# A change to a kernel

A Trainium2 kernel in Tile. Each change is traced through the code before it is run; then its result is given, and at the end why.

## The inputs

From the reference program:

~~~python
D_MODEL = 1024
BATCH = 1
SEQ = 256
DEPTH = 2
HEAD_DIM = 64
ROPE_THETA = 10000.0
NORM_EPS = 1e-6
D_FF = 4 * D_MODEL
Q_BLOCK = 128
A_HEADS = D_MODEL // (2 * HEAD_DIM)
IDX_HEADS = 4
DSA_TOPK = 256
B_HEADS = D_MODEL // (2 * HEAD_DIM)
B_KV_GROUPS = 2
CMP_BLOCK = 32
CMP_STRIDE = 16
CMP_HIDDEN = 256
SLC_BLOCK = 64
SLC_TOPN = 16
WINDOW = 512
C_HEADS = D_MODEL // (2 * HEAD_DIM)
EVEN_SPLITS = (A_HEADS * HEAD_DIM, HEAD_DIM, HEAD_DIM, IDX_HEADS * HEAD_DIM, HEAD_DIM, IDX_HEADS, B_HEADS * HEAD_DIM, 6 * B_KV_GROUPS * HEAD_DIM, 3 * B_HEADS)
EVEN_IN = sum(EVEN_SPLITS)
EVEN_MIX = (A_HEADS + B_HEADS) * HEAD_DIM
ODD_MIX = C_HEADS * 2 * HEAD_DIM
ODD_IN = 3 * ODD_MIX
N_MIXERS = 2
N_POOL_LAYERS = (DEPTH + 1) // 2
N_MOBA_LAYERS = DEPTH // 2
POOL_WINDOWS = (2, 4, 8, 16)
N_POOL_GROUPS = len(POOL_WINDOWS)
POOL_GROUP = D_MODEL // N_POOL_GROUPS
N_HEADS = D_MODEL // HEAD_DIM
MOBA_BLOCK = 256
MOBA_TOPK = 3
Q_CHUNK = 128
NUM_BUCKETS = 32
EPS = 1e-6
def setup_inputs(seed=0):
    out = dict(first_inputs(seed))
    for name, value in second_inputs(seed + 1).items():
        if name != "x":
            out[name + "_2"] = value
    return out
def setup_inputs(seed=0):
    import zlib
    import numpy as np
    out = dict(_drawn_inputs(seed))
    spreads = {}
    factors = {'even_cmp_pe': 8.0,
     'odd_lambda': 8.0,
     'norm_mix_2': 8.0,
     'norm_mlp_2': 4.654,
     'pool_scale_2': 4.25,
     'norm_final_2': 7.892,
     'rel_bias_2': 4.937}
    for name, (base, spread) in spreads.items():
        noise = np.random.default_rng([zlib.crc32(name.encode()), seed]).standard_normal(out[name].shape)
        drawn = base * np.exp(spread * noise) if base else spread * noise
        out[name] = jnp.asarray(drawn.astype(out[name].dtype))
    for name, factor in factors.items():
        out[name] = (out[name] * factor).astype(out[name].dtype)
    return out
~~~

## The kernel

This version passes the check below. Parts that the changes do not touch are left out, as marked.

~~~python
import math
from collections import deque
from contextlib import ExitStack
import concourse.bass as bass
import concourse.tile as tile
from concourse import mybir
from concourse._compat import with_exitstack
F32 = mybir.dt.float32
F32R = mybir.dt.float32r
BF16 = mybir.dt.bfloat16
I32 = mybir.dt.int32
AF = mybir.ActivationFunctionType
ALU = mybir.AluOpType
AX = mybir.AxisListType
D = 1024
T = 256
NK = 8
EPS = 1e-6
NEG = -1e30
LAMBDA_INIT = 0.8 - 0.6 * math.exp(-0.3)
C0_W = 476
K_ID, K_C, K_S, K_CM, K_M2, K_DG, K_BM = 0, 128, 256, 384, 414, 798, 926
K_END = 934
V_MIX0, V_MIX1, V_MLP0, V_MLP1, V_FIN, V_MIX0B, V_MIX1B, V_MLP0B, V_MLP1B, V_PS, V_FINB = range(11)
PIECE, PIECE_ATT, RAW_RING, WP_RING = 1024, 512, 4, 3
AHEAD = 2
SUMS_AT, ROWS_AT, HID_AT, HOOK_AT = 8, 4, 10, 8
F_TOPK = 2.4
F_NSA, F_DSA = (0.45, 0.45), (0.7, 0.7)
F_DIFF0, F_DIFF1 = (0.7, 0.7), (0.6, 0.6)
F_MOBA0, F_MOBA1 = (0.8, 0.8), (0.6, 0.6)
class Background:
    def __init__(self):
        self.q = []
    def add(self, gen, front=False):
        e = [gen, 0.0]
        self.q.insert(0 if front else len(self.q), e)
        return e
    def elapse(self, us):
        for e in self.q:
            e[1] -= us
    def step(self):
        e = next((e for e in self.q if e[1] <= 0), None)
        if e is None:
            e = min(self.q, key=lambda e: e[1])
            self.elapse(e[1])
        e[1] = 0.0
        try:
            v = next(e[0])
        except StopIteration:
            self.q = [o for o in self.q if o is not e]
            return 0.0
        if v < 0:
            e[1] = -v
            return 0.0
        self.elapse(v)
        e[1] = 0.0
        return v
    def fill(self, us):
        while us > 0 and self.q:
            us -= self.step()
    def finish(self, e=None):
        while self.q if e is None else any(o is e for o in self.q):
            self.step()
@with_exitstack
def two_blocks_kernel(ctx: ExitStack, tc: tile.TileContext, A, out):
    nc = tc.nc
    ctx.enter_context(tc.manual_schedule())
    pool = lambda name, bufs, **k: ctx.enter_context(tc.tile_pool(name=name, bufs=bufs, **k))
    const = pool("const", 1)
    big = pool("big", 1)
    rawp = pool("rawp", RAW_RING)
    wp = pool("wp", WP_RING)
    gp = pool("gp", 2)
    work = pool("work", 15)
    small = pool("small", 4)
    PS = bass.MemoryType.PSUM
    acc_p = pool("acc_p", 4, space=PS)
    mm_p = pool("mm_p", 2, space=PS)
    tp_p = pool("tp_p", 1, space=PS)
    pv_p = pool("pv_p", 1, space=PS)
    dram = pool("dram", 1, space=bass.MemoryType.DRAM)
    V, S, G, PE = nc.vector, nc.scalar, nc.gpsimd, nc.tensor
    bg = Background()
    fill = bg.fill
    def act(o, i, func=AF.Copy, **k):
        S.activation(o, i, func, **k)
    def tt(o, a, b, op, eng=None):
        (eng or V).tensor_tensor(o, a, b, op=op)
    def stt(o, a, s, b, op0, op1, **k):
        V.scalar_tensor_tensor(o, a, s, b, op0=op0, op1=op1, **k)
    def ts(o, a, s0, s1, op0, op1=None):
        if op1 is None:
            V.tensor_scalar(o, a, s0, None, op0=op0)
        else:
            V.tensor_scalar(o, a, s0, s1, op0=op0, op1=op1)
    def w2k(dt=F32, n=512, name="w2k"):
        return work.tile([128, n], dt, tag="w2k", name=name)
    def sm(n, tag, bufs=4):
        return small.tile([128, n], F32, tag=tag, bufs=bufs, name=tag)
    def att(n, name, dt=F32):
        return big.tile([128, n], dt, tag=name, name=name)
    def mm(ps, a, b, start, stop):
        PE.matmul(ps, a, b, start=start, stop=stop, skip_group_check=True)
    def mm3(ps, a, b, first, last):
        mm(ps, a[0], b[0], first, False)
        mm(ps, a[0], b[1], False, False)
        mm(ps, a[1], b[0], False, last)
    x = big.tile([128, NK, T], F32, name="x")
    xh = big.tile([128, NK, T + 2], F32R, name="xh")
    xl = big.tile([128, NK, T + 2], F32R, name="xl")
    vecs = const.tile([128, 11, 8], F32, name="vecs")
    kc = const.tile([128, K_END], F32, name="kc")
# ... lines 114 to 117 left out
    ones = const.tile([128, 128], F32, name="ones")
    ident16 = const.tile([128, 128], BF16, name="ident16")
    diag16 = const.tile([128, 128], BF16, name="diag16")
    pet = const.tile([128, 2, 16], F32, name="pet")
    w2t = const.tile([128, 2, 2, 64], F32, name="w2t")
    subg = const.tile([128, 1], F32, name="subg")
    bmod = const.tile([128, 96], F32, name="bmod")
    ccol = const.tile([128, 8], F32, name="ccol")
    cact = const.tile([128, D], F32, name="cact")
    mod = const.tile([128, 96], F32, name="mod")
    items = []
    def want(key, ap, n=2048):
        items.append((key, ap, n))
    for c, n in ((0, C0_W), (1, 512), (3, 256), (None, 0), (2, 512), (4, 512)):
        if c is None:
# ... lines 133 to 139 left out
    def want_mlp(name, up, down, o):
        for s in range(16 + AHEAD):
            if s < 16:
                want((name, "u", s), up[o + s])
            if s >= AHEAD:
                want((name, "d", s - AHEAD), down[o + s - AHEAD])
# ... lines 146 to 164 left out
    class Weights:
        def __init__(self):
            self.raw, self.hl = {}, {}
            self.cur = -1
            self.i = self.o = 0
            self.lows = deque()
            self.size = PIECE
        def load(self, i):
            if i < len(items):
                _, ap, n = items[i]
                self.raw[i] = rawp.tile([128, 2048], F32, tag="raw", name="raw")
                nc.sync.dma_start(self.raw[i][:, :n], ap)
        def high(self):
# ... lines 178 to 183 left out
            if o == 0:
                self.hl[i] = (wp.tile([128, 2048], F32R, tag="whi", name="whi"),
                              wp.tile([128, 2048], F32R, tag="wlo", name="wlo"))
            act(self.hl[i][0][:, o:e], self.raw[i][:, o:e])
            self.lows.append((i, o, e))
            self.i, self.o = (i + 1, 0) if e == n else (i, e)
        def low(self):
            i, o, e = self.lows.popleft()
            hi, lo = self.hl[i]
            tt(lo[:, o:e], self.raw[i][:, o:e], hi[:, o:e].bitcast(F32), ALU.subtract)
            if e == items[i][2]:
                del self.raw[i]
                self.load(i + RAW_RING)
        def piece(self):
            self.high()
            if len(self.lows) > 1:
                self.low()
        def progress(self, frac):
            t = self.cur + WP_RING - 1
            while self.i < len(items) and (self.i < t or (self.i == t and self.o < frac * items[t][2])):
                self.piece()
            if frac == 1.0:
                while self.lows:
                    self.low()
        def get(self, *key):
            self.cur += 1
            assert items[self.cur][0] == key, (items[self.cur][0], key)
            while self.i <= self.cur:
                self.high()
            while self.lows and self.lows[0][0] <= self.cur:
                self.low()
            self.hl.pop(self.cur - 1, None)
            if self.raw.pop(self.cur - 1, None) is not None:
                self.load(self.cur - 1 + RAW_RING)
            n = items[self.cur][2]
            if key[0] == "w1":
                return self.raw[self.cur]
            return [t[:, :n] for t in self.hl[self.cur]]
    W = Weights()
    class Modulation:
        def __init__(self):
            self.t, self.n = {}, 0
        def load(self, i):
            if i < 96:
                self.t[i] = gp.tile([128, D], F32, tag="graw", name="graw")
                nc.sync.dma_start(self.t[i], A["w_mod"][i])
        def start(self):
            self.load(0)
            self.load(1)
            t = sm(8, "silu", 1)
            act(t, ccol, AF.Exp, scale=-1.0)
            yield -1.0
            ts(t, t, 1.0, None, ALU.add)
            V.reciprocal(t, t)
            tt(t, t, ccol, ALU.mult)
            for h in range(2):
                dg = diag(t[:, 4 * h:4 * h + 4], 4)
                yield -1.5
                rw = as_rows(dg)
                yield 0.9
                act(cact[:, h * 512:(h + 1) * 512], rw)
        def step(self):
            i = self.n
            if i < 96:
                self.n += 1
                raw = self.t.pop(i)
                stt(raw, raw, 1.0, cact, ALU.mult, ALU.mult, accum_out=mod[:, i:i + 1])
                self.load(i + 2)
    M = Modulation()
    def scaled_split(k, g):
        scaled_high(k, g)
        scaled_low(k, g)
    def scaled_high(k, g):
        act(xh[:, k, :T], x[:, k, :], AF.Copy, scale=g)
    def scaled_low(k, g):
        stt(xl[:, k, :T], x[:, k, :], g, xh[:, k, :T].bitcast(F32), ALU.mult, ALU.subtract)
    def rsqrt(ss, n, scale):
        v = sm(8, "rs_v")[:, :n]
        ts(v, ss, scale, EPS, ALU.mult, ALU.add)
        return rsqrt_of(v, n)
    def rsqrt_of(v, n):
        t = sm(8, "rs_t")[:, :n]
        y = sm(8, "rs_y")[:, :n]
        ts(t.bitcast(I32), v.bitcast(I32), 1, None, ALU.logical_shift_right)
        ts(y.bitcast(I32), t.bitcast(I32), -1.0, float(0x5f3759df), ALU.mult, ALU.add)
        ts(v, v, -0.5, None, ALU.mult)
        for _ in range(3):
            tt(t, y, y, ALU.mult)
            tt(t, t, v, ALU.mult)
            stt(y, t, 1.5, y, ALU.add, ALU.mult)
        return y
    def diag(r, n):
        dg = w2k(name="dg")[:, :n * 128]
        tt(dg.rearrange("p (a t) -> p a t", a=n), ident[:, None, :].to_broadcast([128, n, 128]),
           r[:, :, None].to_broadcast([128, n, 128]), ALU.mult)
        return dg
    def ps_tile(p, name):
        return p.tile([128, 512], F32, tag={acc_p: "acc", mm_p: "mm", tp_p: "tp", pv_p: "pv"}[p], name=name)
    def as_rows(dg, p=tp_p):
        n = dg.shape[1]
        ps = ps_tile(p, "rw")
        mm(ps[:, :n], ones, dg, True, True)
        return ps[:, :n]
    def pair(j):
        return x[:, 2 * j:2 * j + 2, :].rearrange("p a t -> p (a t)")
    class Stats:
        def __init__(self, w=None, p=tp_p):
            self.ps, self.w, self.sq, self.p = None, w, {}, p
            self.m = 1 if w is None else w.shape[2]
        def square(self, j):
            self.sq[j] = w2k(name="sq")
            act(self.sq[j], pair(j), AF.Square)
            if j in (1, 2) and self.w is None:
                tt(self.sq[0], self.sq[0], self.sq.pop(j), ALU.add, G)
        def sum(self, j):
            if j not in self.sq:
                return
            sq = self.sq.pop(j)
            if self.ps is None:
                self.ps = ps_tile(self.p, "ss")
            m = self.m
            for i in range(2):
                wk = ones[:, 0:1] if self.w is None else self.w[:, 2 * j + i, :]
                for b in range(2):
                    mm(self.ps[:, b * m:(b + 1) * m], sq[:, i * T + b * 128:i * T + (b + 1) * 128], wk,
                       j == 0 and i == 0 and b == 0, j == 3 and i == 1)
        def sums(self):
            for j in range(4):
                self.sum(j)
        def cols(self):
            return self.ps[:, :2 * self.m]
        def rstd(self, name):
            y = small.tile([128, 2], F32, tag=name, bufs=1, name=name)
            V.tensor_copy(y, rsqrt(self.cols(), 2, 1.0 / D))
            return y
    def run(gen, at=None):
        n = 0
        while True:
            try:
                next(gen)
            except StopIteration as e:
                return e.value
            n += 1
            if at and n in at:
                at[n]()
    def g_tok(key, w):
        ps = [acc_p.tile([128, 512], F32, tag="acc", name="pj") for _ in range(2)]
        for it in range(2):
            hi, lo = (t.rearrange("p (k n) -> p k n", k=4) for t in W.get(*key, it))
            for kk in range(4):
                k = 4 * it + kk
                for b in range(2):
                    sl = slice(b * 128, (b + 1) * 128)
                    mm3(ps[b][:, :w], (xh[:, k, sl], xl[:, k, sl]), (hi[:, kk, :], lo[:, kk, :]),
                        k == 0, k == NK - 1)
                    W.progress((2 * kk + b + 1) / 8)
                    yield 0.65 * w / 512
        return ps
# ... lines 342 to 358 left out
    class Gather:
        def __init__(self, n):
            self.n, self.i = n, 0
            self.ps = None
        def gen(self, key, parts):
            hi, lo = (t.rearrange("p (k m n) -> p k m n", k=2, m=8) for t in W.get(*key))
            if self.ps is None:
                self.ps = [acc_p.tile([128, 512], F32, tag="acc", name="dn") for _ in range(4)]
# ... lines 367 to 375 left out
    def shifted(ps, rb, scale, o):
        t = w2k(name="sc")
        bias = sm(2, "bias")
        for m in range(2):
            sl = slice(m * T, (m + 1) * T)
            tt(t[:, sl], ps[m][:, :T], rb, ALU.mult)
            ts(bias[:, m:m + 1], ps[m][:, T:T + 1], scale or 1.0, None, ALU.mult)
        for m in range(2):
            sl = slice(m * T, (m + 1) * T)
            act(o[:, sl], t[:, sl], AF.Identity if scale else AF.Relu, bias=bias[:, m:m + 1], scale=scale or 1.0)
    def mlp(name, st, shift, hook=lambda s, part: None):
        g = Gather(16)
        parts, R = {}, {}
        W.size = PIECE
        def sums():
            st.sums()
            R["dg"] = diag(rsqrt(st.cols(), 2, 1.0 / D), 2)
        def rows():
            rb = R["rb"] = att(T, "rb")
            V.tensor_copy(rb, as_rows(R["dg"], acc_p))
            hidden(0)
        def hidden(s):
            ps = P.pop(s)
            r = w2k(name="r")
            if shift:
                shifted(ps, R["rb"], None, r)
            else:
                stt(r.rearrange("p (a t) -> p a t", a=2), ps.rearrange("p (a t) -> p a t", a=2), 0.0, b2(R["rb"]),
                    ALU.max, ALU.mult)
            hh = w2k(F32R, name="hh")
            act(hh, r, AF.Square)
            act(r, r, AF.Square)
            parts[s] = (hh, r)
        def lower(s):
            hh, r = parts[s]
            hl = w2k(F32R, name="hl")
            tt(hl, r, hh.bitcast(F32), ALU.subtract)
            parts[s] = [(hh[:, i * T:(i + 1) * T], hl[:, i * T:(i + 1) * T]) for i in range(2)]
        P = {}
# ... lines 415 to 431 left out
        W.size = PIECE_ATT
        return g
    def b2(r):
        return r[:, None, :].to_broadcast([128, 2, T])
    def rope(ps, c0, nh, Ct, St, o):
        v = ps[:, c0:c0 + nh * 64].rearrange("p (h d) -> p h d", d=64)
        t1 = w2k(name="t1")[:, :nh * 64].rearrange("p (h d) -> p h d", d=64)
        t2 = w2k(name="t2")[:, :nh * 64].rearrange("p (h d) -> p h d", d=64)
        tt(t1, v, Ct[:, None, :].to_broadcast([128, nh, 64]), ALU.mult)
        tt(t2[:, :, 0:32], v[:, :, 32:64], St[:, None, 0:32].to_broadcast([128, nh, 32]), ALU.mult)
        tt(t2[:, :, 32:64], v[:, :, 0:32], St[:, None, 32:64].to_broadcast([128, nh, 32]), ALU.mult)
        tt(o.rearrange("p (h d) -> p h d", d=64), t1, t2, ALU.add, G)
    def transposes(srcs, dst):
        for i in range(0, len(srcs), 2):
            n = min(2, len(srcs) - i)
            ps = tp_p.tile([128, 512], F32, tag="tp", name="tps")
            for j in range(n):
                for b in range(2):
                    PE.transpose(ps[:, j * T + b * 128:j * T + (b + 1) * 128], srcs[i + j][b], ident)
            act(dst[:, i * T:(i + n) * T], ps[:, :n * T])
    def scale_p(p, r):
        ts(p[:, 0:256], p[:, 0:256], r[:, 1:2], None, ALU.mult)
        ts(p[:, 256:384], p[:, 256:384], r[:, 0:1], None, ALU.mult)
    class Unit:
        def __init__(self, q, k, biases=None, tb=None, norm=None, fin=None, vec_evac=False):
            self.q, self.k, self.biases, self.tb, self.norm, self.fin = q, k, biases, tb, norm, fin
            self.vec_evac = vec_evac
        def scores(self):
            ps = mm_p.tile([128, 512], F32, tag="mm", name="sc")
            msk = self.biases is not None
            mm(ps[:, 0:256], self.q[:, 128:256], self.k, True, not msk)
            mm(ps[:, 256:384], self.q[:, 0:128], self.k[:, 0:128], False, not msk)
            if msk:
                (b1, c1), b0 = self.biases
                mm(ps[:, c1:256], ident16, b1, False, True)
                mm(ps[:, 256:384], ident16, b0, False, True)
            self.ps = ps
        def top(self):
            ps = self.ps
            nm = self.nm = sm(2, "nm")
            if self.tb is None:
                src = ps
                V.tensor_reduce(nm[:, 1:2], ps[:, 0:256], AX.X, ALU.max, negate=True)
                V.tensor_reduce(nm[:, 0:1], ps[:, 256:384], AX.X, ALU.max, negate=True)
            else:
                src = w2k(name="lg")
# ... lines 478 to 484 left out
        def exp(self):
            src, nm = self.src, self.nm
            self.p = w2k(name="p")
            self.l = sm(2, "l")
            act(self.p[:, 0:256], src[:, 0:256], AF.Exp, bias=nm[:, 1:2], accum_out=self.l[:, 1:2])
            act(self.p[:, 256:384], src[:, 256:384], AF.Exp, bias=nm[:, 0:1], accum_out=self.l[:, 0:1])
        def normalise(self):
            r = sm(2, "r")
            V.reciprocal(r, self.l)
            if self.norm is None:
                scale_p(self.p, r)
            else:
                self.p = self.norm(self.p, r)
        def transpose(self):
            self.tps = None
            if self.p is not None:
                p = self.p
                ps = self.tps = tp_p.tile([128, 512], F32, tag="tp", name="pT")
                PE.transpose(ps[:, 0:128], p[:, 256:384], ident)
                PE.transpose(ps[:, 128:256], p[:, 0:128], ident)
                PE.transpose(ps[:, 256:384], p[:, 128:256], ident)
        def evac(self):
            if self.tps is not None:
                self.pT = w2k(name="pTs")
                if self.vec_evac:
                    V.tensor_copy(self.pT[:, 0:384], self.tps[:, 0:384])
                else:
                    act(self.pT[:, 0:384], self.tps[:, 0:384])
    post = deque()
    def attend(units, f1, f2):
        n = len(units)
        for i in range(n + 3):
            if i < n:
                units[i].scores()
                bg.elapse(0.75)
            fill(f1)
            if 2 <= i < n + 2:
                units[i - 2].transpose()
                bg.elapse(0.35)
            if i < n:
                units[i].top()
            if 2 <= i < n + 2:
                units[i - 2].evac()
            if i < n:
                units[i].exp()
            if 1 <= i <= n:
                units[i - 1].normalise()
            if post:
                post.popleft()()
            if i >= 3 and units[i - 3].fin:
                units[i - 3].fin(units[i - 3])
                bg.elapse(0.7)
            fill(f2)
        while post:
            post.popleft()()
            fill(f1 + f2)
    def pv_pair(ps, pTs, vs, first, last):
        for i in range(2):
            mm(ps[64 * i:64 * i + 64, 0:T], vs[i][0], pTs[i][:, 0:256], first, False)
        for i in range(2):
            mm(ps[64 * i:64 * i + 64, 128:256], vs[i][1], pTs[i][:, 256:384], False, last)
    def o_split(ps, oh, ol):
        act(oh, ps)
        tt(ol, ps, oh.bitcast(F32), ALU.subtract)
        return oh, ol
    def o_tiles():
        return [big.tile([128, 4, T], F32R, tag=t, name=t) for t in ("opA", "opB")]
    half_rows = [slice(64 * g, 64 * g + 64) for g in range(2)]
    causal = ((diag16, 128), diag16)
    dup = lambda t, c: t[:, None, c:c + 64].to_broadcast([128, 2, 64])
    def tok_tabs(r):
        tabs = small.tile([128, 4, 2, 64], F32, tag="tabs", bufs=1, name="tabs")
        for b in range(2):
            for i, (t, f) in enumerate(((ropeC, 1.0), (ropeS, 1.0), (ropeC, 0.125), (ropeS, 0.125))):
                ts(tabs[:, i, b, :], t[:, b, :], r[:, b:b + 1], f, ALU.mult, ALU.mult)
        return tabs
    def rope8(ps, tabs, t0):
        ro = []
        for b in range(2):
            o = w2k(name="ro")
            rope(ps[b], 0, 8, tabs[:, t0, b, :], tabs[:, t0 + 1, b, :], o)
            ro.append(o)
        return lambda n0, n1: [[ro[b][:, 128 * i:128 * i + 128] for b in range(2)] for i in range(n0, n1)]
    G.memset(ones, 1.0)
# ... lines 569 to 571 left out
    W.raw[0] = rawp.tile([128, 2048], F32, tag="raw", name="raw")
# ... lines 573 to 586 left out
    W.size = C0_W
# ... lines 588 to 593 left out
    W.size = PIECE
# ... lines 595 to 597 left out
    opA, opB = o_tiles()
    l0 = att(1152, "z")
    ka, ki, ks, kw = (l0[:, 256 * i:256 * i + 256] for i in range(4))
    va = l0[:, 1024:1152].rearrange("p (b d) -> p b d", b=2)
    wi = small.tile([128, 2, 4], F32, tag="wi", bufs=1, name="wi")
    gate = small.tile([128, 2, 24], F32, tag="gate", bufs=1, name="gate")
    gv = gate.rearrange("p b (h c) -> p b h c", c=3)
    qi = att(512, "dq1")
    qb = att(1024, "dq0")
    qa = att(1024, "dk0")
    vsw = att(512, "dv0").rearrange("p (b d) -> p b d", b=2)
    L = {}
    def g_turned(ps, t0, dst, flag):
        t = rope8(ps, L["tabs"], t0)
        yield -5.0
        for i in range(2):
            transposes(t(2 * i, 2 * i + 2), dst[i])
            yield 0.44
        L[flag] = True
    halves_of = lambda t: (t[:, 0:512], t[:, 512:1024])
    def g_main():
        ps = yield from g_tok(("c", 1), 512)
        bg.add(g_turned(ps, 0, (qi, l0[:, 512:1024]), "qi"), True)
        ps = yield from g_tok(("c", 3), 256)
        for b in range(2):
            act(vsw[:, b, :], ps[b][:, 0:256], AF.Copy, scale=L["rt"][:, b:b + 1])
        while not L.get("X"):
            yield -0.3
        hps = acc_p.tile([128, 512], F32, tag="acc", name="hps")
        for c in range(2):
            X = L["X"][c]
            for it in range(2):
                w1 = W.get("w1", c, it)
                for kk in range(8):
                    k = 8 * it + kk
                    sl = slice(kk * 256, (kk + 1) * 256)
                    xs = slice(k * 30, k * 30 + 30)
                    mm(hps[0:30, c * 256:(c + 1) * 256], X[:, xs], w1[:, sl], c == 0 and k == 0, k == 15)
                    W.progress((kk + 1) / 8)
                    yield 0.24
        L["cmp"] = bg.add(g_cmp(hps), True)
        ps = yield from g_tok(("c", 2), 512)
        bg.add(g_turned(ps, 2, halves_of(qb), "qb"), True)
        ps = yield from g_tok(("c", 4), 512)
        bg.add(g_turned(ps, 2, halves_of(qa), "qa"), True)
    def g_prep():
        yield -2.5
        kik = work.tile([128, 512], F32, tag="w2k", name="kik")
        for b in range(2):
            for i in range(2):
                act(kik[:, (2 * i + b) * 128:(2 * i + b + 1) * 128].rearrange("p (a d) -> p a d", a=2),
                    dup(L["kcr"][b], 128 + 64 * i))
        dds = []
        for c, src in ((0, L["kcr"]), (1, L["vct"])):
            dd = work.tile([128, 512], F32, tag="w2k", name="dd")
            dds.append(dd)
            for b in range(2):
                for g in range(2):
                    act(dd[:, (2 * b + g) * 128:(2 * b + g + 1) * 128].rearrange("p (a d) -> p a d", a=2),
                        dup(src[b], 64 * g))
        yield -1.0
        transposes([[kik[:, 256:384], kik[:, 384:512]], [kik[:, 0:128], kik[:, 128:256]]], l0[:, 0:512])
        yield 0.44
        L["ki"] = True
        Xs = []
        for c in range(2):
            dd = dds[c]
            ps = tp_p.tile([128, 512], F32, tag="tp", name="cps")
            for g in range(2):
                for b in range(2):
                    PE.transpose(ps[:, g * T + b * 128:g * T + (b + 1) * 128],
                                 dd[:, (2 * b + g) * 128:(2 * b + g + 1) * 128], ident)
            X = work.tile([128, 16, 2, 15], F32, tag="w2k", name="X")
            for par in range(2):
                rows = half_rows[par]
                for g in range(2):
                    base = ps[rows, g * T + par:g * T + par + 1]
                    src_ap = bass.AP(tensor=base.tensor, offset=base.offset, ap=[base.ap[0], [2, 16], [16, 15]])
                    tt(X[rows, :, g, :], src_ap, pet[rows, c, :, None].to_broadcast([64, 16, 15]), ALU.add)
            Xs.append(X.rearrange("p k g n -> p (k g n)"))
            yield 0.44
        L["X"] = Xs
    def g_cmp(hps):
        hsb = w2k(name="hsb")
        act(hsb[0:30, :], hps[0:30, :])
        yield -1.0
        htp = tp_p.tile([128, 512], F32, tag="tp", name="htp")
# ... lines 685 to 703 left out
        cps = tp_p.tile([128, 512], F32, tag="tp", name="cps2")
        for g in range(2):
            for f in range(2):
                mm(cps[half_rows[g], 0:15], w2t[:, 0, f, :], hx[:, 32 * f + 15 * g:32 * f + 15 * g + 15],
                   f == 0, f == 1)
        kct = small.tile([128, 16], F32, tag="kct", bufs=1, name="kct")
        V.tensor_copy(kct[:, 0:15], cps[:, 0:15])
        vps = tp_p.tile([128, 512], F32, tag="tp", name="vps")
        for f in range(2):
            mm(vps[0:120, 0:64], hrep[:, f].rearrange("p g j n -> p (g j n)"), w2t[:, 1, f, :], f == 0, f == 1)
        vcz = L["vcz"] = work.tile([128, 8, 64], F32, tag="w2k", name="vcz")
        tt(vcz[0:120], vps[0:120, None, 0:64].to_broadcast([120, 8, 64]),
           kc[0:120, K_BM:K_BM + 8, None].to_broadcast([120, 8, 64]), ALU.mult)
        while not L.get("qb"):
# ... lines 718 to 720 left out
        for g in range(2):
            rows = half_rows[g]
            ps = mm_p.tile([128, 512], F32, tag="mm", name="scc")
            for b in range(2):
                for j in range(4):
                    o = (b * 4 + j) * 15
                    mm(ps[:, o:o + 15], qb[rows, j * T + b * 128:j * T + (b + 1) * 128], kct[rows, 0:15],
                       b == 0 and j == 0, True)
            tt(pc[:, 0:240].rearrange("p (b g h n) -> p b g h n", b=2, g=2, h=4)[:, :, g],
               ps[:, 0:120].rearrange("p (b h n) -> p b h n", b=2, h=4),
# ... lines 731 to 746 left out
        ps = tp_p.tile([128, 512], F32, tag="tp", name="pcT")
        for b in range(2):
            PE.transpose(ps[0:120, b * 128:(b + 1) * 128], pc[:, b * 120:(b + 1) * 120], ident)
        pct = L["pct"] = w2k(name="pct")
        V.tensor_copy(pct[0:120, 0:256], ps[0:120, 0:256])
    bg.add(g_main())
    fill(0.6)
# ... lines 754 to 758 left out
    for b in range(2):
        ps = proj0[b]
        r = rt[:, b:b + 1]
        Ck, Sk = tabs[:, 0, b, :], tabs[:, 1, b, :]
        o = w2k(name="kr")
        L["kcr"].append(o)
        rope(ps, 0, 2, Ck, Sk, o[:, 0:128])
        rope(ps, 256, 1, Ck, Sk, o[:, 128:192])
        rope(ps, 348, 1, Ck, Sk, o[:, 192:256])
        vc = w2k(name="vc")[:, 0:128]
        act(vc, ps[:, 128:256], AF.Copy, scale=r)
        L["vct"].append(vc)
        act(va[:, b, :], ps[:, 412:476], AF.Copy, scale=r)
        ts(wi[:, b, :], ps[:, 320:324], r, None, ALU.mult)
# ... lines 773 to 776 left out
    W.size = PIECE_ATT
    bg.add(g_prep(), True)
    bias16 = small.tile([128, 384], BF16, tag="bias16", bufs=1, name="bias16")
    dsa_bias = ((bias16[:, 0:256], 0), bias16[:, 256:384])
    def g_top():
        sc = work.tile([128, 512], F32, tag="w2k", name="score")
        m2 = kc[:, K_M2:K_M2 + 384]
        halves = (slice(0, 256), slice(256, 384))
        while not L.get("qi") or not L.get("ki"):
            yield -0.3
        for h in range(4):
            rows = half_rows[h % 2]
            q = qi[rows, (h // 2) * T:(h // 2 + 1) * T]
            ps = mm_p.tile([128, 512], F32, tag="mm", name="sci")
            mm(ps[:, 0:256], q[:, 128:256], ki[rows, :], True, True)
            mm(ps[:, 256:384], q[:, 0:128], ki[rows, 0:128], False, True)
            rl = w2k(name="rl")
            act(rl[:, 0:384], ps[:, 0:384], AF.Relu)
            yield 0.65
            yield -1.0
            for b, sl in ((1, halves[0]), (0, halves[1])):
                if h == 0:
                    ts(sc[:, sl], rl[:, sl], wi[:, b, 0:1], None, ALU.mult)
                else:
                    stt(sc[:, sl], rl[:, sl], wi[:, b, h:h + 1], sc[:, sl], ALU.mult, ALU.add)
        dgm = kc[:, K_DG:K_DG + 128]
        tt(sc[:, 128:256], sc[:, 128:256], dgm, ALU.add)
        tt(sc[:, 256:384], sc[:, 256:384], dgm, ALU.add)
        selw = work.tile([128, 512], F32, tag="w2k", name="selw")
        src = sc
        for it in range(8):
            m8 = [sm(8, "m8") for _ in halves]
            for i, sl in enumerate(halves):
                V.max(m8[i], src[:, sl])
            for i, sl in enumerate(halves):
                V.match_replace(selw[:, sl], m8[i], src[:, sl], -3e38)
            src = selw
            yield -F_TOPK
        for sl in halves:
            tt(selw[:, sl], selw[:, sl], sc[:, sl], ALU.not_equal)
            stt(bias16[:, sl], selw[:, sl], 1e30, m2[:, sl], ALU.mult, ALU.add)
    bg.add(g_top(), True)
    while not L.get("qb"):
        bg.step()
    ga = Gather(4)
    parts = []
    def nsa_units():
        us = []
        O = {}
        for c in range(4):
            for i, kk in ((1, ks), (2, kw)):
                for g in range(2):
                    def norm(p, r, c=c, g=g, i=i):
                        tt(r, r, gv[:, :, c + 4 * g, i], ALU.mult)
                        scale_p(p, r)
                        return p
                    def fin(u, c=c, i=i):
                        if i == 1:
                            O[c] = pv_p.tile([128, 512], F32, tag="pv", name="o")
                        ps = O[c]
                        o = (i - 1) * 128
                        pv_pair(ps, [u.peer.pT, u.pT],
                                [[vsw[:, b, o + 64 * g:o + 64 * g + 64] for b in range(2)] for g in range(2)],
                                i == 1, False)
                        if i == 2:
                            bg.finish(L["cmp"])
                            for g in range(2):
                                mm(ps[half_rows[g], 0:T], L["vcz"][0:120, c + 4 * g, :], L["pct"][0:120, 0:T],
                                   False, True)
                            parts.append(o_split(ps[:, :T], opA[:, c, :], opB[:, c, :]))
                    u = Unit(qb[half_rows[g], c * T:(c + 1) * T], kk[half_rows[g], :], causal, norm=norm,
                             fin=fin if g else None, vec_evac=g == 0)
                    if g:
                        u.peer = us[-1]
                    us.append(u)
        return us
    def dsa_units():
        us = []
        for c in range(4):
            for g in range(2):
                def fin(u, c=c):
                    ps = pv_p.tile([128, 512], F32, tag="pv", name="o")
                    pv_pair(ps, [u.peer.pT, u.pT], [[va[:, b, :] for b in range(2)]] * 2, True, True)
                    parts.append(o_split(ps[:, :T], xh[:, c, :T], xl[:, c, :T]))
                    if c % 2:
                        i = 2 + c // 2
                        bg.add(ga.gen(("out0", i), parts[2 * i:2 * i + 2]))
                u = Unit(qa[half_rows[g], c * T:(c + 1) * T], ka[half_rows[g], :], dsa_bias,
                         fin=fin if g else None, vec_evac=g == 0)
                if g:
                    u.peer = us[-1]
                us.append(u)
        return us
    bg.add(M.start())
    attend(nsa_units(), *F_NSA)
    bg.finish()
    for i in range(2):
# ... lines 874 to 876 left out
    def res_plain(ga, g, st):
        for j in range(5):
            if j < 4:
                tt(pair(j), ga.ps[j], pair(j), ALU.add)
                for k in (2 * j, 2 * j + 1):
                    scaled_high(k, g[:, k:k + 1])
                st.square(j)
            if j:
                for k in (2 * j - 2, 2 * j - 1):
                    scaled_low(k, g[:, k:k + 1])
        return st
    def mod_step(s, part):
        if s > 2 and (part < 2 or s % 2):
            M.step()
# ... lines 891 to 893 left out
    G.dma_start(lamt, bass.AP(tensor=A["lam"].tensor, offset=A["lam"].offset, ap=[[0, 128], [64, 4], [1, 64]]))
    opA, opB = o_tiles()
    dT = {(h, n): att(1024, f"d{n}{h}") for h in range(2) for n in "qkv"}
    L = {}
    def g_d(half, j):
        ps = yield from g_tok(("d", half, j), 512)
# ... lines 900 to 915 left out
    TB = att(4096, "z").rearrange("p (h j) -> p h j", h=16)
    def t5_bias():
        ps = tp_p.tile([128, 512], F32, tag="tp", name="t5")
        mm(ps[0:16, 0:384], rbt, oht[0], True, True)
        tv = w2k(name="tv")
        tt(tv[0:16, 0:384], ps[0:16, 0:384], oht[1][0:16, :], ALU.add)
        tdr = dram.tile([16, 128, 384], F32, name="tdr")
        G.dma_start(tdr, tv[0:16, None, 0:384].to_broadcast([16, 128, 384]))
        G.dma_start(TB, bass.AP(tensor=tdr.tensor, offset=tdr.offset + 127,
                                ap=[[383, 128], [128 * 384, 16], [1, 256]]))
# ... lines 926 to 945 left out
    def diff_units(half):
        us = []
        vd = dT[half, "v"].rearrange("p (b d) -> p b d", b=2)
        B = {}
        def subln(hp):
            osb, sq = B[hp]
            def d1():
                ps = pv_p.tile([128, 512], F32, tag="pv", name="oss")
                for i in range(4):
                    mm(ps[:, i:i + 1], sq[:, i * 128:(i + 1) * 128], ones[:, 0:1], i == 0, True)
                B["dg", hp] = diag(rsqrt(ps[:, 0:4], 4, 1.0 / 128), 4)
            def d2():
                stt(osb, osb, gsub, as_rows(B["dg", hp]), ALU.mult, ALU.mult)
                oh, ol = (t[:, 2 * hp:2 * hp + 2, :T] for t in ((opA, opB) if half == 0 else (xh, xl)))
                o3 = osb.rearrange("p (a t) -> p a t", a=2)
                act(oh, o3)
                tt(ol, o3, oh.bitcast(F32), ALU.subtract)
                oparts.append([(oh[:, i, :], ol[:, i, :]) for i in range(2)])
                if half:
                    bg.add(ga.gen(("out1", 2 + hp), oparts[-1]))
            post.extend((d1, d2))
        for h in range(4):
            for c in range(2):
                def norm0(p, r, key=h):
                    B["p", key] = p, r
                    return None
                def norm1(p, r, key=h):
                    p0, r0 = B.pop(("p", key))
                    nl = sm(2, "nl")
                    ts(nl, r, nlam, None, ALU.mult)
                    scale_p(p, nl)
                    for sl, i in ((slice(0, 256), 1), (slice(256, 384), 0)):
                        stt(p0[:, sl], p0[:, sl], r0[:, i:i + 1], p[:, sl], ALU.mult, ALU.add)
                    return p0
                def fin(u, h=h):
                    hp, hh = divmod(h, 2)
                    if hh == 0:
                        B[hp] = w2k(name="osb"), w2k(name="sqo")
                    osb, sq = B[hp]
                    ps = pv_p.tile([128, 512], F32, tag="pv", name="o")
                    mm(ps[:, 0:T], vd[:, 0, h * 128:(h + 1) * 128], u.pT[:, 0:256], True, False)
                    mm(ps[:, 128:256], vd[:, 1, h * 128:(h + 1) * 128], u.pT[:, 256:384], False, True)
                    act(osb[:, hh * T:(hh + 1) * T], ps[:, 0:T])
                    act(sq[:, hh * T:(hh + 1) * T], ps[:, 0:T], AF.Square)
                    if hh:
                        subln(hp)
                rows = half_rows[c]
                us.append(Unit(dT[half, "q"][rows, h * T:(h + 1) * T], dT[half, "k"][rows, h * T:(h + 1) * T], causal,
                               norm=norm1 if c else norm0, fin=fin if c else None))
        return us
    post.append(t5_bias)
    attend(diff_units(0), *F_DIFF0)
    for t in rest:
# ... lines 999 to 1003 left out
    fw = small.tile([128, 8, 2], F32, tag="fw", bufs=1, name="fw")
    V.tensor_copy(fw[:, :, 0], ones[:, 0:8])
    tt(fw[:, :, 1], vecs[:, V_FIN, :], vecs[:, V_FIN, :], ALU.mult)
    pmt = [att(1024, f"dv{j}")[:, 0:768].rearrange("p (a n) -> p a n", a=2) for j in range(2)]
    for j in range(4):
        G.dma_start(pmt[j // 2][:, j % 2, :], A["pool_m"][j])
    def mods_of(l):
        ml = mod[:, 48 * l:48 * l + 48]
        tt(ml, ml, bmod[:, 48 * l:48 * l + 48], ALU.add)
        m = ml.rearrange("p (s k) -> p s k", k=8)
        a1, a2 = sm(8, f"a1_{l}", 1), sm(8, f"a2_{l}", 1)
        stt(a1, m[:, 1, :], 1.0, vecs[:, V_MIX0B + l, :], ALU.add, ALU.mult)
        stt(a2, m[:, 4, :], 1.0, vecs[:, V_MLP0B + l, :], ALU.add, ALU.mult)
        return a1, m[:, 0, :], m[:, 2, :], a2, m[:, 3, :], m[:, 5, :]
    MM = {}
    ga1, gps = sm(8, "ga1", 1), sm(8, "gps", 1)
    srh, srl = (t.rearrange("p a t -> p (a t)").rearrange("p (k n) -> p k n", k=8) for t in o_tiles())
    def mods0(s, part):
        mod_step(s, part)
        if s == 14 and part == 1:
            MM[0] = mods_of(0)
            a1, sh1, g1 = MM[0][:3]
            tt(ga1, a1, vecs[:, V_FIN, :], ALU.mult)
            tt(gps, g1, vecs[:, V_PS, :], ALU.mult)
            act(srh, sh1[:, :, None].to_broadcast([128, 8, 128]))
            tt(srl, sh1[:, :, None].to_broadcast([128, 8, 128]), srh.bitcast(F32), ALU.subtract)
    def mods1(s, part):
        mod_step(s, part)
        if s == 15 and part == 2:
            MM[1] = mods_of(1)
    g = mlp("mlp1", res_plain(ga, vecs[:, V_MLP1, :], Stats(p=acc_p)), False, mods0)
    def shift_cols(sh):
        sh2 = sh[:, :, None].to_broadcast([128, 8, 2])
        act(xh[:, :, T:], sh2)
        tt(xl[:, :, T:], sh2, xh[:, :, T:].bitcast(F32), ALU.subtract)
# ... lines 1039 to 1054 left out
    hi, lo = (t.rearrange("p (g k n) -> p g k n", g=4, k=2) for t in W.get("pool"))
    z = [att(1024, f"d{n}0") for n in "qk"]
    zps = []
    for gg in range(2):
        zp = [ps_tile(p, "zp") for p in ((mm_p, mm_p), (tp_p, pv_p))[gg]]
        zps.append(zp)
        for e in range(2):
            g_ = 2 * gg + e
# ... lines 1063 to 1069 left out
    for gg in range(2):
        ps = ps_tile(acc_p, "zs")
# ... lines 1072 to 1078 left out
        act(t, ps)
        zsh.append(t)
        stf.sum(2 * gg)
        stf.sum(2 * gg + 1)
# ... lines 1083 to 1088 left out
    for gg in range(2):
        for b in range(2):
            stt(z[b][:, gg * 512:(gg + 1) * 512], zps[gg][b], r4[:, 2 + b:3 + b], zsh[gg], ALU.mult, ALU.add)
        if gg == 0:
            dg = diag(r4[:, 0:2], 2)
    yps = [ps_tile(acc_p, "yp") for _ in range(4)]
    for j in range(4):
        for i in range(2):
            o = (2 * j + i) * 128
            pm = pmt[j // 2][:, j % 2, :]
            mm(yps[j][:, i * T:(i + 1) * T], z[0][:, o:o + 128], pm[:, 0:256], i == 0, False)
            mm(yps[j][:, i * T + 128:(i + 1) * T], z[1][:, o:o + 128], pm[:, 256:384], False, True)
        if j == 0:
# ... lines 1102 to 1110 left out
    R = {}
    def sums():
        st.sums()
        R["dg"] = diag(rsqrt(st.cols(), 2, 1.0 / D), 2)
    def rows():
        R["rb"] = att(T, "rb")
        V.tensor_copy(R["rb"], as_rows(R["dg"], acc_p))
    def normed_in_place(k, r):
        t = w2k(name="mn")[:, :T]
        stt(t, x[:, k, :], a1[:, k:k + 1], r, ALU.mult, ALU.mult)
        act(xh[:, k, :T], t, AF.Identity, bias=sh1[:, k:k + 1])
        stt(xl[:, k, :T], t, sh1[:, k:k + 1], xh[:, k, :T].bitcast(F32), ALU.add, ALU.subtract)
    pools = ((mm_p, mm_p), (tp_p, pv_p), (acc_p, acc_p), (acc_p, acc_p))
    P = []
# ... lines 1125 to 1135 left out
    def g_m(half):
        for w in range(2 if half else 0):
            for i in range(2):
                ps = yield from g_ch("qk", half, w, i)
                act(dT[half, "qk"[w]][:, i * 512:(i + 1) * 512], ps, AF.Copy, scale=1.0 if w else 0.125)
        ps = yield from g_tok(("v", half), 512)
        for b in range(2):
            act(dT[half, "v"][:, b * 512:(b + 1) * 512], ps[b])
# ... lines 1144 to 1147 left out
    def moba_units(half):
# ... lines 1149 to 1151 left out
        for c in range(4):
            for g in range(2):
                def fin(u, c=c):
                    ps = pv_p.tile([128, 512], F32, tag="pv", name="o")
                    pv_pair(ps, [u.peer.pT, u.pT],
                            [[vd[:, b, (2 * c + g) * 64:(2 * c + g + 1) * 64] for b in range(2)] for g in range(2)],
                            True, True)
                    parts.append(o_split(ps[:, :T], oh[:, c, :T], ol[:, c, :T]))
                    if half and c % 2:
                        i = 2 + c // 2
                        bg.add(ga.gen(("o2", i), parts[2 * i:2 * i + 2]))
# ... lines 1163 to 1181 left out
    rw = as_rows(diag(rsqrt(st.cols(), 2, 1.0 / D), 2))
# ... lines 1183 to 1186 left out
def _consts():
# ... lines 1188 to 1194 left out
    C = np.concatenate([cos, cos], 1).reshape(2, 128, 64).transpose(1, 0, 2)
# ... lines 1196 to 1224 left out
def _arrays(i):
    import numpy as np
    c = np.ascontiguousarray
    def vec(a):
        return a.reshape(8, 128).T
    def up(w):
        return w.reshape(8, 128, -1, 2, 128).transpose(2, 1, 0, 3, 4).reshape(-1, 128, 2048)
    def rows(w):
        return w.reshape(-1, 2, 128, 1024).transpose(0, 2, 1, 3).reshape(-1, 128, 2048)
    def tok(w):
        n = w.shape[1]
        return w.reshape(2, 4, 128, n).transpose(0, 2, 1, 3).reshape(2, 128, 4 * n)
    k, t5, pm = _consts()
    A = {"consts": k, "t5": t5, "pool_m": pm}
# ... lines 1239 to 1245 left out
    qa, ka, va, qi, ki, wi, qb, kvb, gb = (w[:, o[j]:o[j + 1]] for j in range(9))
# ... lines 1247 to 1280 left out
def kernel(**inputs):
# ... lines 1282 to 1287 left out
    for n, a in arrays.items():
        feed[f"in_{n}_dram"] = a
        A[n] = nc.dram_tensor(f"in_{n}_dram", a.shape, mybir.dt.from_np(a.dtype), kind="ExternalInput").ap()
    out = nc.dram_tensor("out_0_dram", (128, NK, T), F32, kind="ExternalOutput").ap()
# ... lines 1292 to 1297 left out
~~~

## The check

Each version is built for the chip and then run in the instruction-level simulator with its race detector on. The run must end, and the outputs must be finite and agree with the reference within bounds. A version can fail by a data race, a semaphore race, a deadlock, NaN or inf, wrong values, a read of memory that it has not written, or a refusal by the build. The simulator fills memory that was never written with NaN and refuses most reads of bytes that still belong to an earlier tile. Tile gives a tile its slot at its first write; tiles of one tag take their slots in the order in which the code first writes them, while other ready work may be reordered; a deadlock over slots is found when the kernel is built.

## Change 1, to the kernel above

~~~diff
--- before.py
+++ after.py
@@ -25,6 +25,7 @@
 PIECE, PIECE_ATT, RAW_RING, WP_RING = 1024, 512, 4, 3
 AHEAD = 2
 SUMS_AT, ROWS_AT, HID_AT, HOOK_AT = 8, 4, 10, 8
+PREP0, PREP1 = 4.0, 3.0
 F_TOPK = 2.4
 F_NSA, F_DSA = (0.45, 0.45), (0.7, 0.7)
 F_DIFF0, F_DIFF1 = (0.7, 0.7), (0.6, 0.6)
@@ -169,6 +170,7 @@
             self.i = self.o = 0
             self.lows = deque()
             self.size = PIECE
+            self.lag = 0.0
         def load(self, i):
             if i < len(items):
                 _, ap, n = items[i]
@@ -200,9 +202,10 @@
                 self.low()
         def progress(self, frac):
             t = self.cur + WP_RING - 1
+            frac -= self.lag
             while self.i < len(items) and (self.i < t or (self.i == t and self.o < frac * items[t][2])):
                 self.piece()
-            if frac == 1.0:
+            if frac == 1.0 - self.lag:
                 while self.lows:
                     self.low()
         def get(self, *key):
@@ -239,9 +242,8 @@
             for h in range(2):
                 dg = diag(t[:, 4 * h:4 * h + 4], 4)
                 yield -1.5
-                rw = as_rows(dg)
+                act(cact[:, h * 512:(h + 1) * 512], as_rows(dg))
                 yield 0.9
-                act(cact[:, h * 512:(h + 1) * 512], rw)
         def step(self):
             i = self.n
             if i < 96:
@@ -433,14 +435,14 @@
         return g
     def b2(r):
         return r[:, None, :].to_broadcast([128, 2, T])
-    def rope(ps, c0, nh, Ct, St, o):
+    def rope(ps, c0, nh, Ct, St, o, eng=G):
         v = ps[:, c0:c0 + nh * 64].rearrange("p (h d) -> p h d", d=64)
         t1 = w2k(name="t1")[:, :nh * 64].rearrange("p (h d) -> p h d", d=64)
         t2 = w2k(name="t2")[:, :nh * 64].rearrange("p (h d) -> p h d", d=64)
         tt(t1, v, Ct[:, None, :].to_broadcast([128, nh, 64]), ALU.mult)
         tt(t2[:, :, 0:32], v[:, :, 32:64], St[:, None, 0:32].to_broadcast([128, nh, 32]), ALU.mult)
         tt(t2[:, :, 32:64], v[:, :, 0:32], St[:, None, 32:64].to_broadcast([128, nh, 32]), ALU.mult)
-        tt(o.rearrange("p (h d) -> p h d", d=64), t1, t2, ALU.add, G)
+        tt(o.rearrange("p (h d) -> p h d", d=64), t1, t2, ALU.add, eng)
     def transposes(srcs, dst):
         for i in range(0, len(srcs), 2):
             n = min(2, len(srcs) - i)
@@ -602,7 +604,11 @@
     wi = small.tile([128, 2, 4], F32, tag="wi", bufs=1, name="wi")
     gate = small.tile([128, 2, 24], F32, tag="gate", bufs=1, name="gate")
     gv = gate.rearrange("p b (h c) -> p b h c", c=3)
-    qi = att(512, "dq1")
+    qi_vcz = att(1024, "dq1")
+    qi, vcz = qi_vcz[:, 0:512], qi_vcz[:, 512:1024].rearrange("p (h d) -> p h d", d=64)
+    xw = att(1024, "dk1")
+    tops = att(1024, "dv1")
+    sc, selw, pct = tops[:, 0:384], tops[:, 384:768], tops[:, 768:1024]
     qb = att(1024, "dq0")
     qa = att(1024, "dk0")
     vsw = att(512, "dv0").rearrange("p (b d) -> p b d", b=2)
@@ -635,13 +641,16 @@
                     mm(hps[0:30, c * 256:(c + 1) * 256], X[:, xs], w1[:, sl], c == 0 and k == 0, k == 15)
                     W.progress((kk + 1) / 8)
                     yield 0.24
+                if it < c:
+                    bg.add(M.start(), True)
+                    W.lag = 0.5
         L["cmp"] = bg.add(g_cmp(hps), True)
         ps = yield from g_tok(("c", 2), 512)
         bg.add(g_turned(ps, 2, halves_of(qb), "qb"), True)
         ps = yield from g_tok(("c", 4), 512)
         bg.add(g_turned(ps, 2, halves_of(qa), "qa"), True)
     def g_prep():
-        yield -2.5
+        yield -PREP0
         kik = work.tile([128, 512], F32, tag="w2k", name="kik")
         for b in range(2):
             for i in range(2):
@@ -655,7 +664,7 @@
                 for g in range(2):
                     act(dd[:, (2 * b + g) * 128:(2 * b + g + 1) * 128].rearrange("p (a d) -> p a d", a=2),
                         dup(src[b], 64 * g))
-        yield -1.0
+        yield -PREP1
         transposes([[kik[:, 256:384], kik[:, 384:512]], [kik[:, 0:128], kik[:, 128:256]]], l0[:, 0:512])
         yield 0.44
         L["ki"] = True
@@ -667,14 +676,14 @@
                 for b in range(2):
                     PE.transpose(ps[:, g * T + b * 128:g * T + (b + 1) * 128],
                                  dd[:, (2 * b + g) * 128:(2 * b + g + 1) * 128], ident)
-            X = work.tile([128, 16, 2, 15], F32, tag="w2k", name="X")
+            X = xw[:, 480 * c:480 * c + 480].rearrange("p (k g n) -> p k g n", k=16, g=2)
             for par in range(2):
                 rows = half_rows[par]
                 for g in range(2):
                     base = ps[rows, g * T + par:g * T + par + 1]
                     src_ap = bass.AP(tensor=base.tensor, offset=base.offset, ap=[base.ap[0], [2, 16], [16, 15]])
                     tt(X[rows, :, g, :], src_ap, pet[rows, c, :, None].to_broadcast([64, 16, 15]), ALU.add)
-            Xs.append(X.rearrange("p k g n -> p (k g n)"))
+            Xs.append(xw[:, 480 * c:480 * c + 480])
             yield 0.44
         L["X"] = Xs
     def g_cmp(hps):
@@ -711,7 +720,6 @@
         vps = tp_p.tile([128, 512], F32, tag="tp", name="vps")
         for f in range(2):
             mm(vps[0:120, 0:64], hrep[:, f].rearrange("p g j n -> p (g j n)"), w2t[:, 1, f, :], f == 0, f == 1)
-        vcz = L["vcz"] = work.tile([128, 8, 64], F32, tag="w2k", name="vcz")
         tt(vcz[0:120], vps[0:120, None, 0:64].to_broadcast([120, 8, 64]),
            kc[0:120, K_BM:K_BM + 8, None].to_broadcast([120, 8, 64]), ALU.mult)
         while not L.get("qb"):
@@ -747,7 +755,6 @@
         ps = tp_p.tile([128, 512], F32, tag="tp", name="pcT")
         for b in range(2):
             PE.transpose(ps[0:120, b * 128:(b + 1) * 128], pc[:, b * 120:(b + 1) * 120], ident)
-        pct = L["pct"] = w2k(name="pct")
         V.tensor_copy(pct[0:120, 0:256], ps[0:120, 0:256])
     bg.add(g_main())
     fill(0.6)
@@ -762,9 +769,9 @@
         Ck, Sk = tabs[:, 0, b, :], tabs[:, 1, b, :]
         o = w2k(name="kr")
         L["kcr"].append(o)
-        rope(ps, 0, 2, Ck, Sk, o[:, 0:128])
-        rope(ps, 256, 1, Ck, Sk, o[:, 128:192])
-        rope(ps, 348, 1, Ck, Sk, o[:, 192:256])
+        rope(ps, 0, 2, Ck, Sk, o[:, 0:128], V)
+        rope(ps, 256, 1, Ck, Sk, o[:, 128:192], V)
+        rope(ps, 348, 1, Ck, Sk, o[:, 192:256], V)
         vc = w2k(name="vc")[:, 0:128]
         act(vc, ps[:, 128:256], AF.Copy, scale=r)
         L["vct"].append(vc)
@@ -779,7 +786,6 @@
     bias16 = small.tile([128, 384], BF16, tag="bias16", bufs=1, name="bias16")
     dsa_bias = ((bias16[:, 0:256], 0), bias16[:, 256:384])
     def g_top():
-        sc = work.tile([128, 512], F32, tag="w2k", name="score")
         m2 = kc[:, K_M2:K_M2 + 384]
         halves = (slice(0, 256), slice(256, 384))
         while not L.get("qi") or not L.get("ki"):
@@ -802,7 +808,6 @@
         dgm = kc[:, K_DG:K_DG + 128]
         tt(sc[:, 128:256], sc[:, 128:256], dgm, ALU.add)
         tt(sc[:, 256:384], sc[:, 256:384], dgm, ALU.add)
-        selw = work.tile([128, 512], F32, tag="w2k", name="selw")
         src = sc
         for it in range(8):
             m8 = [sm(8, "m8") for _ in halves]
@@ -818,6 +823,7 @@
     bg.add(g_top(), True)
     while not L.get("qb"):
         bg.step()
+    W.lag = 0.0
     ga = Gather(4)
     parts = []
     def nsa_units():
@@ -841,7 +847,7 @@
                         if i == 2:
                             bg.finish(L["cmp"])
                             for g in range(2):
-                                mm(ps[half_rows[g], 0:T], L["vcz"][0:120, c + 4 * g, :], L["pct"][0:120, 0:T],
+                                mm(ps[half_rows[g], 0:T], vcz[0:120, c + 4 * g, :], pct[0:120, 0:T],
                                    False, True)
                             parts.append(o_split(ps[:, :T], opA[:, c, :], opB[:, c, :]))
                     u = Unit(qb[half_rows[g], c * T:(c + 1) * T], kk[half_rows[g], :], causal, norm=norm,
@@ -867,7 +873,6 @@
                     u.peer = us[-1]
                 us.append(u)
         return us
-    bg.add(M.start())
     attend(nsa_units(), *F_NSA)
     bg.finish()
     for i in range(2):
~~~

### Trace

1. Hunks in order:
   - `PREP0, PREP1` are added.
   - `self.lag` is added to Weights; `progress` shifts `frac` by it.
   - `M.start` evacuates its `tp` bank before its yield.
   - `rope` takes `eng`.
   - `qi` becomes half of a 1024-wide `dq1` tile whose other half is `vcz`. New tiles are `xw` (tag `dk1`) and `tops` (tag `dv1`: `sc` 0:384, `selw` 384:768, `pct` 768:1024).
   - `g_main` adds `M.start()` and sets the lag when `it < c`.
   - `g_prep` waits longer, and X moves from `w2k` into `xw`.
   - `vcz`, `pct`, `sc` and `selw` lose their `w2k` tiles.
   - The three `kr` ropes add on V.
   - The lag is cleared after `qb`; `fin` reads the new names; the old `bg.add(M.start())` goes.

2. Lag arithmetic. Can the flush test miss? With lag 0.5, `frac` 1.0 becomes 0.5, and `1.0 - self.lag` is exactly 0.5. Fractions are eighths, so 0.125 becomes -0.375 and only 1.0 reaches equality. With lag 0.0 the test is the old one. The flush keeps firing once per item.

3. Lag and the rings. At item cur, t = cur + 2. With lag, item t is converted only to half: n=2048 and limit 1024 at the last call. At the next `get`, cur advances, so that item has `self.i < t`, and the first `progress` finishes it. `get` itself runs `while self.i <= self.cur: self.high()`, then drains the lows up to cur, so a consumer never sees an unconverted part. The `whi`/`wlo` tiles live are at most cur, cur+1 and cur+2, three of `WP_RING` 3. Raw item t was loaded when item t-4 = cur-2 finished its low or was popped, which precedes `get(cur)`. Part of `high` is left out, and the lag only calls it later. Clearing the lag in the middle of an item makes the next call catch up.

4. `if it < c`: (0,0) no, (0,1) no, (1,0) yes, (1,1) no. `M.start` is added exactly once. The insertion happens inside `next(e[0])` of `step`, after the choice of `e`; the later `elapse` loop merely sees the longer list. The new entry starts at 0.0, so it runs next.

5. Does `M.start` now run before `ccol` or `diag`'s inputs exist? The w1 loop runs only after `L["X"]`, which `g_prep` sets, and `g_prep` is added after the projection loop. From there to the old `bg.add(M.start())` no trace-time input load stands in the printed code, and that stretch outside the generators is printed whole. So whatever loaded `ccol` before the old place comes before the new one too. `self.load(0)` and `load(1)` take the two free `graw` slots, so no DMA on the sync queue waits there for a later reader. `cact` is first read in `M.step`, reached after `bg.finish()`.

6. `tp` has one slot. In the old form `rw = as_rows(dg)`, `yield 0.9`, `act(...)` left the bank live across a yield. At the new place, `g_cmp` or `g_turned` could write a new `tp` tile in that gap, whose slot would wait for a reader traced later. The diff puts `act(cact..., as_rows(dg))` before the yield, so the bank is read before any other generator is stepped. In the other direction, a `tp` tile held by someone else across a yield would block `as_rows`: `transposes` evacuates before returning, `g_prep` reads `ps` by the `tt` calls before its yield, and `vps`, `pcT` are read at once. Lines after `htp` in `g_cmp` are left out; no guess is made about them.

7. `acc` slots: `hps` one, then c2 two, c4 two, against four. `g_cmp` and `g_turned` enter the front at 0.0. Each is stepped, evacuating `hps` and reading the c2 pair, before `g_main` goes on to c4. `M.start` uses no `acc` bank.

8. `w2k` liveness. The five moved users (X twice, `vcz`, `pct`, `sc`, `selw`) leave the ring. Longer waits hold two `kr` and two `vc` until `dd` is written, then `kik` and two `dd` over `PREP1`. `g_tok` of c1 yields 16 × 0.65 = 10.4 µs, and `g_turned`'s tiles come after it. Together, 7 plus two `ro`, two rope temporaries and one `dg` is 12 of 15.

9. `xw` coverage. X is `[128,16,2,15]` = 480 columns; c=1 covers 480:960 of 1024. For each c the two `par` halves and two `g` write all rows and all `(k, g, n)`. The matmul reads `X[:, k*30:k*30+30]`, last 450:480, all written. Its fp32 SBUF operand on partitions 0–127 is the former form.

10. `tops` coverage. At h=0, `ts(sc[:, sl], ...)` writes 0:256 and 256:384 before `stt` reads them. `match_replace` writes both halves of `selw` before `src = selw`. `pct[0:120, 0:256]` is written and `pct[0:120, 0:T]` read, T=256. The three ranges 0:384, 384:768 and 768:1024 do not meet.

11. `vcz`: 512 columns as 8×64, written on `0:120`, read on `vcz[0:120, c + 4 * g, :]`. Is it written before `fin` reads? `bg.finish(L["cmp"])` stands immediately before those matmuls, and `L["cmp"]` is set before c2 yields `qb`. The names are closures: `g_cmp`, `g_top` and `fin` no longer assign them in printed lines, so no unbound local arises there.

12. Tag reuse. `dq1`, `dk1`, `dv1` are 1024 wide again in `dT`, so no tag grows. `dT`'s tiles are first written in the second mixer, after `bg.finish()` has traced every reader of `qi`, `xw`, `tops` and `vcz`. The slots can be released, with no circular wait.

13. `rope` on V: the add takes two SBUF inputs, both starting at partition 0. The Trainium skill's Vector page warns of inputs starting in different quadrants; that does not apply. The semaphores come from Tile for this same-engine read after write.

14. Weighing: nothing met in the printed lines fails. The riskiest access is `M.start`'s early use of the single `tp` slot amid `g_cmp`; `act(cact[:, h * 512:(h + 1) * 512], as_rows(dg))` before the yield closes it, with a residue in the unseen lines of `g_cmp`. The forecast is a pass.

Verdict before the run: it passes the check (chance of passing: 88 in 100).

### Result

The version passed the check.

## Why change 1 passed

A near version deadlocked:

~~~text
DeadlockException: Deadlock detected!
Tile htp_655 (needed by I-656, InstMatmult from kernel.py::696) is waiting for a slot of tag 'tp' of pool 'tp_p' (bufs=1); all of that tag's slots are held by rw_653.
Tile raw_689 (needed by I-690, InstDMACopy from kernel.py::178) is waiting for a slot of tag 'raw' (without tag= or offset=, a tile's tag is its name) of pool 'rawp' (bufs=4); all of that tag's slots are held by raw_583, raw_603, raw_605, raw_640.
If the tiles on a line above must be live at the same time, raise bufs= for their tag or give some of them another tag.
  line 1298, in kernel: with tile.TileContext(nc) as tc:
~~~

From that version to this one:

~~~diff
--- before.py
+++ after.py
@@ -243,7 +243,6 @@
                 dg = diag(t[:, 4 * h:4 * h + 4], 4)
                 yield -1.5
-                rw = as_rows(dg)
+                act(cact[:, h * 512:(h + 1) * 512], as_rows(dg))
                 yield 0.9
-                act(cact[:, h * 512:(h + 1) * 512], rw)
         def step(self):
             i = self.n
~~~

The change queues `bg.add(M.start(), True)` inside the w1 loop, so the generator now runs close to `g_cmp`, and both take tiles of tag `tp`, which has one slot: `tp_p = pool("tp_p", 1, space=PS)`. `as_rows` writes such a tile. What keeps the version sound is `act(cact[:, h * 512:(h + 1) * 512], as_rows(dg))` placed before `yield 0.9`: the bank's only reader is issued before another generator can be stepped.

The near version differs only there. It issued `rw = as_rows(dg)`, yielded, and read `rw` after the yield. In that gap `g_cmp` reached its next `tp` tile. The message says so: `htp_655`, needed by I-656, waits for the slot of tag `tp` held by `rw_653`. Under `tc.manual_schedule()` the reader of `rw` stands on its engine behind work of `g_cmp` that needs that write, so the slot is not released. The rule comes from the message and the stated check: tiles of one tag take slots at their first writes, in code order, and slot deadlocks are found at build.

The second line of the message, `raw_689` waiting behind four `raw` tiles, is likely a consequence of the same stop; the message does not link the two.

In the kernel before change 1 the split form stood too; `bg.add(M.start())` came only after `while not L.get("qb")`, when `g_cmp` was likely past `htp`.

On a chip. No chip run of this version is shown, and a pass in the simulator leaves that open.

The trace in hindsight. Step 6 decided it: it named the one-slot `tp` tag, the old gap across `yield 0.9`, and the line that closes it. The near version's message confirms that gap with `rw_653` and `htp_655`.

Step 8 is incomplete rather than shown false: its "12 of 15" leaves out tiles of `g_cmp`, whose lines are partly left out; the pass settles that the build found slots.

Step 6 left the lines after `htp` open and step 3 the hidden part of `high`; the pass settles both for the build and the simulator. Recounted and right: 16 × 0.65 = 10.4, 480 columns of X, the three `tops` ranges.

One sentence of step 7 is false by the printed code: after `bg.add(g_turned(ps, 2, halves_of(qb), "qb"), True)`, `g_main` runs on to the first yield inside c4's `g_tok`, so the first c4 product is issued before `g_turned` reads the c2 pair. The step's conclusion holds, because `hps` is evacuated by then and the c2 pair and one c4 tile are three of the four `acc` slots.

To carry over. When a generator that fills a single-slot PSUM tag is moved to run among others using that tag, check that every reader of its tile is issued before its next yield.
